# A change to a kernel

A Trainium2 kernel in raw Bass. Each change is traced through the code before it is run; then its result is given, and at the end why.

## The inputs

From the reference program:

~~~python
D_MODEL = 1024
BATCH = 1
SEQ = 256
DEPTH = 2
N_MIXERS = 2
DN_HEADS = 8
DN_HEAD_DIM = 128
DN_DIM = DN_HEADS * DN_HEAD_DIM
DN_CONV = 4
DN_CHUNK = 64
DN_IN = 4 * DN_DIM + 2 * DN_HEADS
MB_HEADS = 8
MB_HEAD_DIM = D_MODEL // MB_HEADS
MB_DIM = MB_HEADS * MB_HEAD_DIM
MB_BLOCK = 256
MB_TOPK = 3
MB_QCHUNK = 16
D_FF = 4 * D_MODEL
RMS_EPS = 1e-6
N_DN_LAYERS = (DEPTH + 1) // 2
N_MB_LAYERS = DEPTH // 2
DEPTH_2 = 1
CHUNK = 64
Q_BLOCK = 128
MEM_LEN = 256
HEAD_DIM = 64
BR_W = 512
N_BRANCH = 4
A_HEADS = BR_W // (2 * HEAD_DIM)
F_HEADS = BR_W // HEAD_DIM
CONV_W = BR_W
CONV_K = 31
SC_W = BR_W
SC_K = 3
IN_COLS = 3 * BR_W + (3 * BR_W + F_HEADS) + 2 * CONV_W + 3 * SC_W
X_HEADS = 4
X_HEAD_DIM = 128
X_W = X_HEADS * X_HEAD_DIM
D_FF_2 = 2816
FFN_K = 3
EPS = 1e-6
_drawn_inputs = setup_inputs
def setup_inputs(seed=0):
    out = dict(first_inputs(seed))
    for name, value in second_inputs(seed + 1).items():
        if name != "x":
            out[name + "_2"] = value
    return out
def setup_inputs(seed=0):
    import zlib
    import numpy as np
    out = dict(_drawn_inputs(seed))
    spreads = {}
    factors = {'dn_out_norm_g': 3.51,
     'b_fgt_2': 33.992,
     'lam_q1_2': 7.963,
     'lam_k1_2': 5.698,
     'lam_k2_2': 5.034,
     'diff_norm_2': 2.888,
     'b_glu_2': 8.0,
     'conv_dw_b_2': 4.078,
     'conv_ln_g_2': 2.929,
     'conv_ln_b_2': 8.0,
     'b_gate_2': 8.0,
     'ffn_dw_b_2': 3.634,
     'mlp_norm_g': 2.805}
    for name, (base, spread) in spreads.items():
        noise = np.random.default_rng([zlib.crc32(name.encode()), seed]).standard_normal(out[name].shape)
        drawn = base * np.exp(spread * noise) if base else spread * noise
        out[name] = __import__('jax').numpy.asarray(drawn.astype(out[name].dtype))
    for name, factor in factors.items():
        out[name] = (out[name] * factor).astype(out[name].dtype)
    return out
~~~

## The kernel

This version passes the check below. Parts that the changes do not touch are left out, as marked.

~~~python
from contextlib import ExitStack
import concourse.bass as bass
from concourse import mybir
F32 = mybir.dt.float32
F32R = mybir.dt.float32r
I32 = mybir.dt.int32
ALU = mybir.AluOpType
ACT = mybir.ActivationFunctionType
AX = mybir.AxisListType.X
P = 128
T = 256
NT = T // P
D = 1024
KT = D // P
RING = 4
RAW = 2
AHEAD = 3
UNIT = 2048
# ... lines 19 to 21 left out
    def __init__(self, sem, value, step=0):
        self.sem, self.value, self.step = sem, value, step
        self.done = (sem, value)
    def at(self, i):
        return self.value + self.step * i if self.step else self.value
class Signal:
    def __init__(self, sem):
        self.sem, self.count = sem, 0
    def next(self):
        self.count += 1
        return Mark(self.sem, self.count)
    def many(self, n):
        return [self.next() for _ in range(n)]
    def loop(self, iterations, n):
        out = [Mark(self.sem, self.count + k + 1, n) for k in range(n)]
        self.count += n * iterations
        return out
class Use:
    def __init__(self, bank, n, step=0):
        self.bank, self.n, self.step, self.ps = bank, n, step, bank.ps
        self.filled, self.freed = bank.filled, bank.freed
        self.done = (bank.freed, n + 1)
# ... lines 44 to 47 left out
        self.ps, self.filled, self.freed, self.count = ps, filled, freed, 0
# ... lines 49 to 57 left out
        self.sem, self.n = sem, 0
# ... lines 59 to 71 left out
    def __init__(self, U, use=None, dst=None, tokens=False, scale=1.0, uses=None):
        self.U, self.use, self.dst, self.tokens, self.scale, self.uses = U, use, dst, tokens, scale, uses
class Norm:
    def __init__(self, act_tile, dve_before, dve_after, pool_tile, g, pe=None, act_parts=None, dve_parts=None,
                 parts=None, ready=None, pe_tile=None, act_part=None, dve_part=None, dve_half=None, hi=None):
        self.act_tile, self.dve_before, self.dve_after = act_tile, dve_before, dve_after
# ... lines 78 to 81 left out
        self.hi = hi
# ... lines 83 to 88 left out
        self.max, self.normalise, self.scaled, self.y_lo = max, normalise, scaled, y_lo
        self.root = root
def build(nc, A, out):
    ctx = ExitStack()
    with ctx:
        def sb(name, shape, dt=F32, c=ctx):
            return c.enter_context(nc.sbuf_tensor(name, shape, dt))
        def sem(name):
            return ctx.enter_context(nc.semaphore(name))
        raw = sb("raw", [P, RAW, UNIT])
        whi = sb("whi", [P, RING, UNIT], F32R)
        wlo = sb("wlo", [P, RING, UNIT], F32R)
# ... lines 101 to 104 left out
        hid_flat = [sb(n_, [P, 4 * T + 32], F32R) for n_ in ("hhi", "hlo")]
        hhi, hlo = (b_[:, at_:at_ + 4 * T].rearrange("p (a b t) -> p a b t", a=2, b=2)
# ... lines 107 to 132 left out
        for b in range(8):
            ps = ctx.enter_context(nc.psum_tensor(f"bank{b}", [P, 512], F32))
            banks.append(Bank(ps, sem(f"filled{b}"), sem(f"freed{b}")))
        G, O = banks[:4], banks[4:]
        raw_in = [sem(f"raw_in{s}") for s in range(RAW)]
        hi_ready, lo_ready, unit_begun = sem("hi_ready"), sem("lo_ready"), sem("unit_begun")
# ... lines 139 to 143 left out
        hid_sq = Signal(sem("hid_sq"))
# ... lines 145 to 147 left out
        hid_lo = Signal(sem("hid_lo"))
# ... lines 149 to 164 left out
        def f32(ap):
            return ap.bitcast(F32)
# ... lines 167 to 190 left out
        def load(sp, U, src, n=0, i=0):
            s = U % RAW
            if U >= RAW:
                sp.wait_ge(lo_ready, at_unit(U - RAW + 1, n, i))
# ... lines 195 to 198 left out
        def split_hi(act, U, n=0, i=0):
            V = U + AHEAD
            if not n and V >= total_units:
                return
            s = V % RING
            r = V % RAW
            act.wait_ge(raw_in[r], 16 * (V // RAW + 1) + (16 * (n // RAW) * i if n else 0))
            if V >= RING:
                act.wait_ge(unit_begun, at_unit(V - RING + 2, n, i))
            nc.scalar.activation(whi[:, s, :], raw[:, r, :], ACT.Copy).then_inc(hi_ready, 1)
        def split_lo(dve, U, n=0, i=0):
            V = U + AHEAD
            if not n and V >= total_units:
                return
            s = V % RING
# ... lines 214 to 219 stand in the diff
            for half, arrived in ((0, first_in), (1, raw_in[0])):
                sp.dma_start(raw[:, 0, FIRST[half]].rearrange("p (k n) -> p k n", k=KT // 2),
                             src[:, 4 * half:4 * half + 4, :]).then_inc(arrived, 16)
        def first_split_hi(act, half):
            act.wait_ge(raw_in[0] if half else first_in, 16)
            nc.scalar.activation(whi[:, 0, FIRST[half]], raw[:, 0, FIRST[half]], ACT.Copy)\
                .then_inc(hi_ready if half else first_hi.sem, 1)
        def first_split_lo(dve, half):
            if half:
                dve.wait_ge(hi_ready, 1)
            else:
                dve.wait_ge(first_hi.sem, first_hi.value)
            nc.vector.tensor_tensor(wlo[:, 0, FIRST[half]], raw[:, 0, FIRST[half]], f32(whi[:, 0, FIRST[half]]),
                                    ALU.subtract).then_inc(lo_ready if half else first_lo.sem, 1)
        def first_product(pe, use, norm):
            wh, wl = wview(whi, 0, KT), wview(wlo, 0, KT)
            pe.wait_ge(use.freed, use.n)
            for half in range(2):
                tiles = [(f, k) for f in range(2) for k in range(4 * half, 4 * half + 4)]
                for q in (half, 2 + half):
                    pe.wait_ge(norm.hi[q].sem, norm.hi[q].value)
                if half:
                    pe.wait_ge(hi_ready, 1)
# ... lines 243 to 250 left out
                if half:
                    pe.wait_ge(lo_ready, 1)
# ... lines 253 to 279 left out
        def narrow_copy(act, use, n):
            act.wait_ge(use.filled, use.n + 1)
            nc.scalar.activation(head_rows[0:n, 0:T], use.ps[0:n, 0:T], ACT.Copy).then_inc(use.freed, 1)
# ... lines 283 to 291 left out
        def after_norm_product(pe, use, wh, wl, ahi, alo, norm):
            def product(f, k, w, x, start=False, stop=False):
                return pe.matmul(use.ps[:, f * T:(f + 1) * T], w[:, k, f * P:(f + 1) * P], x[:, k, :], start=start,
                                 stop=stop, skip_group_check=True)
            for half in range(2):
                tiles = [(f, k) for f in range(2) for k in range(4 * half, 4 * half + 4)]
                for q in (half, 2 + half):
                    pe.wait_ge(norm.hi[q].sem, norm.hi[q].value)
# ... lines 300 to 309 left out
        def gemm_features(pe, U, use, ahi, alo, n=0, i=0, kts=KT, wk0=0, begins=True, norm=None):
            s = U % RING
            pe.wait_ge(lo_ready, at_unit(U + 1, n, i))
# ... lines 313 to 326 left out
        def wide_features(pe, U, uses, n=0, i=0, norm=None, between=None):
            s = U % RING
            pe.wait_ge(lo_ready, at_unit(U + 1, n, i))
# ... lines 330 to 336 left out
            if norm:
                for half in range(2):
                    for q in (half, 2 + half):
                        pe.wait_ge(norm.hi[q].sem, norm.hi[q].value)
# ... lines 341 to 368 left out
        def copy_low(act, dst, uses, copied, i=0, f=None):
# ... lines 370 to 378 left out
        def add_low(dve, dst, uses, copied, i=0, f=None):
            for f in range(2) if f is None else [f]:
                part = dst[:, f * T:(f + 1) * T]
                dve.wait_ge(copied[f].sem, copied[f].at(i))
                nc.vector.tensor_tensor(part, uses[f].ps[:, 0:T], part, ALU.add).then_inc(uses[f].freed, 1)
        def features_part(pe, U, use, ahi, alo, first, last):
            s = U % RING
            if first == 0:
                pe.wait_ge(lo_ready, U + 1)
# ... lines 388 to 397 left out
        def tile_product(pe, U, tok, norm, t):
            s = U % RING
            if t == 0:
                pe.wait_ge(lo_ready, U + 1)
# ... lines 402 to 405 left out
            for half in range(2):
                pe.wait_ge(norm.hi[2 * t + half].sem, norm.hi[2 * t + half].value)
# ... lines 408 to 413 left out
            for half in range(2):
                part = norm.parts[2 * t + half]
# ... lines 416 to 442 left out
        def gemm_tokens(pe, U, use, ahi, alo, between=None):
# ... lines 444 to 457 left out
        def gemm_rows(pe, U, uses, ahi, alo, first=False, last=False, n=0, i=0):
# ... lines 459 to 475 left out
        def gemm_rows_by_tile(pe, Us, uses, operands, ready, first=False, between=None, late=None):
            for t in range(NT):
                ts = slice(t * P, (t + 1) * P)
                for n, U in enumerate(Us):
# ... lines 480 to 486 left out
                    for k in range(2):
                        if late and t == 0 and n == len(Us) - 1:
                            pe.wait_ge(late[k].sem, late[k].value)
                        for c in range(2):
# ... lines 491 to 493 left out
                            done = n == len(Us) - 1 and k == 1
# ... lines 495 to 567 left out
        def load_gain(pool, g, units=0):
# ... lines 569 to 601 left out
        def transposed_norm(src, g_ap, src_ready, dst_hi, dst_lo, spread=None):
# ... lines 603 to 607 left out
            hi = x_hi.many(4)
# ... lines 609 to 622 left out
            def dve_after(dve, t):
                for k in range(2):
                    dve_half(dve, t, k)
# ... lines 626 to 638 left out
            def part(dst, q):
# ... lines 640 to 670 left out
        def add_normed_rows(uses, g_ap):
# ... lines 672 to 681 left out
            def dve_before(dve, t):
                gain_loaded(dve, g)
                for k in range(2):
                    use, squared = uses[2 * t + k], r.ss[2 * t + k]
                    if k:
                        dve_mean_square(dve, r, t)
                    dve.wait_ge(squared.sem, squared.value)
                    nc.vector.tensor_tensor(norm_x[:, t, HALF[k]], use.ps[:, :], gain_buf(g)[:, HALF[k]], ALU.mult)\
                        .then_inc(use.freed, 1)
            def dve_after(dve, t):
                for use in uses[2 * t:2 * t + 2]:
                    dve.wait_ge(use.freed, use.n + 1)
                dve.wait_ge(r.rs[t].sem, r.rs[t].value)
                for k in range(2):
                    nc.vector.scalar_tensor_tensor(h[:, t, HALF[k]], norm_x[:, t, HALF[k]],
                                                   nrs[:, r.c + t:r.c + t + 1], h[:, t, HALF[k]],
                                                   ALU.mult, ALU.add).then_inc(marks[2 * t + k].sem, 1)
            return Norm(act_tile, dve_before, dve_after, lambda pool, t: pool_root(pool, r, t), g,
                        ready=lambda t, k: marks[2 * t + k].done)
        def norm_in_place(src_ready, g_ap):
# ... lines 702 to 709 left out
            def dve_after(dve, t):
                dve.wait_ge(r.rs[t].sem, r.rs[t].value)
                gain_loaded(dve, g)
                for k in range(2):
                    nc.vector.scalar_tensor_tensor(h[:, t, HALF[k]], h[:, t, HALF[k]],
                                                   nrs[:, r.c + t:r.c + t + 1], gain_buf(g)[:, HALF[k]],
                                                   ALU.mult, ALU.mult).then_inc(marks[2 * t + k].sem, 1)
# ... lines 717 to 729 left out
        def dve_tiles(dve, *chain):
            for t in range(NT):
                dve_tile_of(dve, t, *chain)
# ... lines 733 to 744 left out
        def dve_hand_over(dve, add, norm, last, kv=None):
# ... lines 746 to 797 left out
        def mlp(up, down, norm):
# ... lines 799 to 818 left out
            def act_a(act, U, p_, uses, hi_, re_, copied, n=0, i=0):
# ... lines 820 to 823 left out
                nc.scalar.activation(hid_r[:, p_, :], hid_r[:, p_, :], ACT.Relu).then_inc(re_.sem, 1)
# ... lines 825 to 838 left out
            def pe_f(pe):
# ... lines 840 to 843 left out
                with pe.Fori(0, loop) as i:
                    wide_features(pe, L[0], ul[0], 4, i)
                    pe.wait_ge(hid_lo.sem, lo_s[1].value + 2 * i)
# ... lines 847 to 851 left out
                pe.wait_ge(hid_lo.sem, lo_s[1].value + 2 * loop)
# ... lines 853 to 919 left out
        def deltanet_in(norm):
            W = A["dn_w_in"][0]
            units = [unit(features(W, 256 * u)) for u in range(12)]
# ... lines 923 to 928 left out
            first_tap, silus = a2d.many(12), Signal(sem("dn_silu")).many(12)
            squares = Signal(sem("dn_square")).many(8)
            al, e1, e2, l1 = Signal(sem("dn_scalar_act")).many(4)
            z_d, u_d, g_d = Signal(sem("dn_scalar_dve")).many(3)
            roots = dict(zip((1, 0), Signal(sem("dn_root")).many(2)))
            gates_spread = Signal(sem("dn_gates_spread")).many(4)
# ... lines 935 to 945 left out
            def act_square_sums(act, x):
                act.wait_ge(uss[x].filled, uss[x].n + 1)
                nc.scalar.activation(sum_rows[x], uss[x].ps[:, :], ACT.Copy).then_inc(uss[x].freed, 1)
# ... lines 949 to 955 left out
            def pe_in(pe):
                for u in range(12):
                    if u == 0:
                        first_product(pe, uses[0], norm)
# ... lines 960 to 968 stand in the diff
                        pe_square_sums(pe, 1)
                        pe.wait_ge(tables_built, 1)
                        pe.wait_ge(g_d.sem, g_d.value)
# ... lines 972 to 984 left out
            def act_square(act, u):
                act.wait_ge(silus[u].sem, silus[u].value)
                s2 = slice(2 * u, 2 * u + 2)
# ... lines 988 to 998 stand in the diff
                    for f in range(2):
                        ft = 2 * u + f
                        ins = nc.scalar.activation(qkv[:, ft, :], uses[u].ps[:, f * T:(f + 1) * T], ACT.Copy,
# ... lines 1002 to 1059 left out
            def dve_square_means(dve, x):
                dve.wait_ge(ust[x].filled, ust[x].n + 1)
                turned = ust[x].ps[:, :].rearrange("p (j t c r) -> p j t c r", j=2, t=NT, c=4)
                heads = msn[:, 16 * x:16 * x + 16].rearrange("p (t c j) -> p j t c", t=NT, c=4)
# ... lines 1064 to 1096 left out
        def deltanet_chains(proj):
# ... lines 1098 to 1118 left out
            moved, cleared = Signal(sem("dn_block_moved")).many(4), Signal(sem("dn_block_cleared")).many(4)
            blocks_turned = Signal(sem("dn_blocks_turned"))
            turned = [blocks_turned.many(4) for s in range(5)]
            nbk_d = Signal(sem("dn_nbk")).next()
            egc_a, kl_a = Signal(sem("dn_decay")).many(2)
            kdec_d = Signal(sem("dn_decay_dve")).next()
            rq_d = Signal(sem("dn_query_roots")).next()
            keys_spread = Signal(sem("dn_keys_spread")).many(4)
            keys_staged, keys_hi = (Signal(sem(n_)).next() for n_ in ("dn_keys_staged", "dn_keys_hi"))
            ident_in = Signal(sem("dn_ident_in")).many(4)
            b_done = Signal(sem("dn_b_done")).many(4)
            z_silu = Signal(sem("dn_z_silu")).next()
            o_ss, o_ms, o_rt = (Signal(sem(n_)).many(2) for n_ in ("dn_o_squares", "dn_o_means", "dn_o_roots"))
            on_d = [Signal(sem(f"dn_on{g}")).many(2) for g in range(2)]
            y_hi, y_lo = ([Signal(sem(f"dn_y_{w}{g}")).many(2) for g in range(2)] for w in ("hi", "lo"))
            q_d = Signal(sem("dn_qs")).many(2)
# ... lines 1135 to 1324 left out
            def act_key_rows(act):
                act.wait_ge(uT.filled, uT.n + 1)
                nc.scalar.activation(row_parts[:, 0:P], uT.ps[:, 0:P], ACT.Copy).then_inc(keys_hi.sem, 1)
            def act_ident(act, c):
                act.wait_ge(uG[c].freed, uG[c].n + 1)
                nc.scalar.activation(xt[c][:, :, 0:64], bc3(block_ident, 4), ACT.Copy).then_inc(ident_in[c].sem, 1)
            def act_turned(act, c, use):
                act.wait_ge(use.filled, use.n + 1)
                nc.scalar.activation(flat(xi_[c]), use.ps[:, 0:256], ACT.Copy).then_inc(use.freed, 1)
# ... lines 1334 to 1356 left out
            def act_levels(act):
                for s in range(6):
                    for c in range(4):
# ... lines 1360 to 1362 left out
                        nc.scalar.activation(flat(yb_[c])[rows], use.ps[rows, 0:256], ACT.Copy).then_inc(use.freed, 1)
# ... lines 1364 to 1375 left out
            def act_copy(act, dst, use):
                act.wait_ge(use.filled, use.n + 1)
                nc.scalar.activation(flat(dst), use.ps[:, :], ACT.Copy).then_inc(use.freed, 1)
# ... lines 1379 to 1384 left out
            def act_output(act):
# ... lines 1386 to 1410 left out
                for g in range(2):
                    for pr in range(2):
                        act.wait_ge(uY[g][pr].freed, uY[g][pr].n + 1)
                        nc.scalar.activation(parts[g][pr][0], ytmp(g, pr), ACT.Copy).then_inc(y_hi[g][pr].sem, 1)
# ... lines 1415 to 1436 left out
            def dve_key_rows(dve):
                dve.wait_ge(keys_hi.sem, keys_hi.value)
                nc.vector.tensor_tensor(row_parts[32:48, 0:P], uT.ps[32:48, 0:P], f32(row_parts[32:48, 0:P]),
                                        ALU.subtract).then_inc(uT.freed, 1)
# ... lines 1441 to 1491 left out
            def dve_levels(dve):
# ... lines 1493 to 1500 left out
                for s in range(6):
# ... lines 1502 to 1513 left out
                            move_block(c - 1)
                    if s < 4:
# ... lines 1516 to 1523 stand in the diff
                    n = 4 * g + hd
                    ins = nc.vector.tensor_scalar(vb[g][t][:, hd, :], blk(uV[g][t], hd), beta[:, t, n:n + 1], None, ALU.mult)
                ins.then_inc(uV[g][t].freed, 1)
            def dve_output(dve):
# ... lines 1528 to 1566 left out
                for n in range(5):
# ... lines 1568 to 1578 left out
                    if n:
                        g, pr = pairs_[n - 1]
                        dve.wait_ge(y_hi[g][pr].sem, y_hi[g][pr].value)
                        nc.vector.tensor_tensor(parts[g][pr][1], ytmp(g, pr), f32(parts[g][pr][0]), ALU.subtract)\
                            .then_inc(y_lo[g][pr].sem, 1)
# ... lines 1584 to 1592 left out
            def pool_f(pool):
                for g in range(2):
                    hs = slice(4 * g, 4 * g + 4)
# ... lines 1596 to 1598 left out
            return Part(pe=pe_f, act=act_f, dve=dve_f, pool=pool_f, on_d=on_d[0], y=y_lo, parts=parts[0] + parts[1],
                        pe_turn=pool_first)
        def rows_gemm(W, operands, ready, inner=None):
# ... lines 1602 to 1605 left out
            def pe_f(pe):
# ... lines 1607 to 1609 left out
                    gemm_rows(pe, us[k], acc, *operands[k], first=(k == 0))
                if inner:
                    inner.pe(pe)
# ... lines 1613 to 1629 stand in the diff
            return ap.rearrange("p (f t) -> p f t", f=2)
        def block_of(W, c0, bank, dst=None, tokens=False, scale=1.0, row=0):
            return Block(U=unit(features(W, c0, row)), use=bank.use(), dst=dst, tokens=tokens, scale=scale)
# ... lines 1633 to 1637 left out
        def block_copy(act, b):
            act.wait_ge(b.use.filled, b.use.n + 1)
            nc.scalar.activation(b.dst, b.use.ps[:, :], ACT.Copy, scale=b.scale).then_inc(b.use.freed, 1)
# ... lines 1641 to 1649 left out
        def attend(e, q_use, k_use, v_use, q, k, v, n_lane, kind, slopes=None, ydst=None,
# ... lines 1651 to 1765 left out
            def act_turn(act, lanes=range(n_lane)):
                for x in [x for x in t_lanes if x in lanes]:
                    act.wait_ge(ut[x].filled, ut[x].n + 1)
                    nc.scalar.activation(buf[x], ut[x].ps[:, 0:W_], ACT.Copy).then_inc(ut[x].freed, 1)
# ... lines 1770 to 1896 left out
        def attention_dve(dve, a, e):
            if e == a.e + 1:
                a.max(dve)
            elif e == a.e + 2:
                a.normalise(dve)
            elif e == a.e + 4:
                (a.scaled if a.diff else a.y_lo)(dve)
            elif e == a.e + 5 and a.diff:
                a.y_lo(dve)
# ... lines 1906 to 1913 left out
        def moba(norm, WO):
            W = A["mb_w_in"][0]
# ... lines 1916 to 1922 left out
            heads = []
# ... lines 1924 to 1978 left out
        def forget_gates(norm):
            un, ug, uc, ur = O[0].use(), O[0].use(), O[1].use(), O[2].use()
            rows_staged, rows_hi, row_select = (Signal(sem(n_)).next() for n_ in
# ... lines 1982 to 2010 left out
            def dve_f(dve):
# ... lines 2012 to 2037 left out
                nc.vector.tensor_tensor(lf, lt[0], lt[3], ALU.subtract).then_inc(f_d.sem, 1)
# ... lines 2039 to 2052 left out
            def act_rows(act):
                act.wait_ge(ur.filled, ur.n + 1)
                nc.scalar.activation(row_parts[:, :], ur.ps[:, 0:T], ACT.Copy, scale=-1.0).then_inc(rows_hi.sem, 1)
# ... lines 2056 to 2060 left out
            def act_select(act):
                nc.scalar.activation(gate_rows, row_of[:, 0:8].unsqueeze(2).broadcast_to((P, 8, P)),
                                     ACT.Copy).then_inc(row_select.sem, 1)
            return Part(rows=(pe_rows, act_rows, dve_rows, act_select, ur, row_select), pe=pe_f, act=act_f, dve=dve_f, pe_cum=pe_cum, dve_cum=dve_cum, uc=uc, pe_turn=pe_turn,
                        act_copy=act_copy)
        def block2(norm, gates0):
            W = A["w_in_2"][0]
# ... lines 2068 to 2074 left out
            CONV, SHORT, TRIO, MIX = 0, 4, 10, 22
            LN = MIX + 7
# ... lines 2077 to 2089 left out
            ys_d, ys_h, ys_lo = (Signal(sem(n_)).next() for n_ in ("short_f32", "short_hi", "short_lo"))
# ... lines 2091 to 2121 left out
            def dve_short_lo(dve):
                dve.wait_ge(ys_h.sem, ys_h.value)
                nc.vector.tensor_tensor(blo[:, 12:16, :].rearrange("p f t -> p (f t)"), sbb,
                                        f32(bhi[:, 12:16, :].rearrange("p f t -> p (f t)")),
                                        ALU.subtract).then_inc(ys_lo.sem, 1)
# ... lines 2127 to 2138 left out
            def dve_glu(dve, j):
                b, fs = S[CONV + 2 + j], slice(2 * j, 2 * j + 2)
# ... lines 2141 to 2144 left out
            for n in range(4):
                base = 0 if n < 2 else 1536
                for j in range(3):
                    S.append(block_of(W, base + 512 * j + 256 * (n % 2), bank(), trio_views(n)[j], j == 2,
                                      0.125 if j == 0 else 1.0))
# ... lines 2150 to 2156 stand in the diff
            y_conv = tap_done.many(len(taps))[-1]
            u_ready = Signal(sem("conv_u_ready")).many(2)
            def dve_taps(dve, n):
                if n == 0:
                    dve.wait_ge(u_ready[1].sem, u_ready[1].value)
                for j, f in taps[quota[n]:quota[n + 1]]:
# ... lines 2163 to 2178 left out
            added = Signal(sem("branch_added"))
            prods, hi_m, lo_m = [added.many(1) for j in range(4)], [], []
            sg = [[common[:, 0:512], common[:, 512:1024]], [common[:, 1024:1536], common[:, 6776:7288]]]
            macc = [common[:, 7288:7800]] + [common[:, 1024 + 512 * j:1536 + 512 * j] for j in range(1, 4)]
            heads, acc, gate_uses, ln = [], [], {}, []
            gate_at, branch_at, rows_at = {}, {}, {}
# ... lines 2185 to 2188 left out
            for item in order:
                norm_bank()
                if isinstance(item, tuple):
# ... lines 2192 to 2195 left out
                    continue
                if item == 0:
                    for n in range(4):
# ... lines 2199 to 2202 left out
                        heads.append(attend(
# ... lines 2204 to 2210 left out
                            ydst=(lambda part, _, n=n: (bhi, blo)[part][:, 2 * n:2 * n + 2, :].rearrange(
                                "p f t -> p (f t)")) if diff else
                            (lambda part, p_, m=m: (bhi, blo)[part][:, 4 + 2 * m + p_, :])))
# ... lines 2214 to 2220 stand in the diff
                    S.append(block_of(WG, D * g + 256 * j, bank()))
                    gate_uses[j, g] = S[-1].use
                if j in (1, 2):
                    if j == 1:
                        acc.extend(b.use() for b in O)
                    rows_at[len(S)] = j - 1
# ... lines 2227 to 2234 stand in the diff
            r_p = Signal(sem("conv_root")).next()
            r_d, n_d, s_a, y_lo = (Signal(sem(n_)).next()
                                   for n_ in ("conv_root_diag", "conv_normed", "conv_hi", "conv_lo"))
# ... lines 2238 to 2289 left out
            def act_silu(act):
# ... lines 2291 to 2296 left out
                nc.scalar.activation(bhi[:, 8:12, :], conv_y, ACT.Copy).then_inc(s_a.sem, 1)
            def dve_lo(dve):
                dve.wait_ge(s_a.sem, s_a.value)
                nc.vector.tensor_tensor(blo[:, 8:12, :], conv_y, f32(bhi[:, 8:12, :]), ALU.subtract)\
                    .then_inc(y_lo.sem, 1)
            branch_ready = [heads[0].ready + heads[1].ready, heads[2].ready + heads[3].ready,
                            [y_lo.done], [ys_lo.done]]
            def act_gate(act, e):
# ... lines 2305 to 2307 left out
                if g > 1 or j > 1:
                    m = prods[j + 2][0] if j < 2 else prods[j - 2][2 if g > 1 else 0]
                    act.wait_ge(m.sem, m.value)
                for f in range(2):
                    c = 8 * g + 2 * j + f
                    ins = nc.scalar.activation(sg[j % 2][g % 2][:, f * T:(f + 1) * T], use.ps[:, f * T:(f + 1) * T],
# ... lines 2314 to 2319 stand in the diff
                for place, c in enumerate(BRANCHES[b]):
                    n = 2 * b + c
                    p_ = 2 * b + place
# ... lines 2323 to 2328 stand in the diff
                    nc.vector.tensor_tensor(sg_, uses[c].ps[:, :], sg_, ALU.mult).then_inc(uses[c].freed, 1)
                    dve.wait_ge(uses[c].freed, uses[c].n + 1)
                    if p_ == 1:
                        dve.wait_ge(uses[0].freed, uses[0].n + 1)
                    else:
                        dve.wait_ge(prods[j][p_ - 2].sem, prods[j][p_ - 2].value)
                    nc.vector.tensor_tensor(macc[j], macc[j], sg_, ALU.add).then_inc(prods[j][p_ - 1].sem, 1)
            def pe_f(pe):
                for e, b in enumerate(S):
                    if e in rows_at:
                        j = rows_at[e]
                        pe.wait_ge(lo_m[j].sem, lo_m[j].value)
                        gemm_rows(pe, b.U, acc, hhi[:, j % 2], hlo[:, j % 2], first=(j == 0))
                    elif e in branch_at:
                        j, half = branch_at[e]
# ... lines 2344 to 2350 left out
                    else:
                        late = [a for a in heads if a.diff and e == a.e + 3]
                        block_product(pe, b, norm=None if e else norm,
                                      between=(lambda pe: late[0].turn(pe, [2])) if late else None)
# ... lines 2355 to 2362 left out
                    for a in heads:
                        attention_pe(pe, a, e)
                    if e == LN:
                        pe_mean(pe)
                    elif e == LN + 2:
                        pe_var(pe)
# ... lines 2369 to 2375 stand in the diff
                        attention_act_early(act, a, e)
                    split_hi(act, b.U)
                    for a in heads:
                        attention_act_late(act, a, e)
                    if e == LN + 5:
# ... lines 2381 to 2397 left out
                    elif e == TRIO + 4:
                        gates0.rows[3](act)
                    if e == TRIO + 1:
# ... lines 2401 to 2407 stand in the diff
                            .then_inc(hi_m[j].sem, 1)
                split_hi(act, last_rows[0])
# ... lines 2410 to 2421 stand in the diff
                        dve_short_lo(dve)
                    if e == LN + 3:
                        dve_var(dve)
                    if CONV + 2 <= e < SHORT:
                        dve_glu(dve, e - CONV - 2)
                    elif SHORT + 4 <= e < TRIO:
# ... lines 2428 to 2433 stand in the diff
                        gates0.dve_cum(dve)
                    elif e == SHORT + 5:
                        gates0.rows[2](dve)
                    if SHORT <= e < LN - 1:
                        dve_taps(dve, e - SHORT)
                    if e == LN + 1:
# ... lines 2440 to 2446 stand in the diff
                                                f32(hhi[:, j % 2].rearrange("p k n -> p (k n)")),
                                                ALU.subtract).then_inc(lo_m[j].sem, 1)
                split_lo(dve, last_rows[0])
            def pool_f(pool):
# ... lines 2451 to 2457 left out
                heads[0].root(pool)
                heads[1].root(pool)
                pool_root(pool)
            return Part(pe=pe_f, act=act_f, dve=dve_f, pool=pool_f, acc=acc, last=last_rows[1])
        def memory_block(j, norm):
# ... lines 2463 to 2467 left out
            def act_f(act):
                act.wait_ge(b.use.filled, b.use.n + 1)
                dst = xk[:, 2 * j:2 * j + 2, :] if j < 2 else xv[:, :, 256 * (j - 2):256 * (j - 1)]
                nc.scalar.activation(dst, two(b.use.ps[:, :]), ACT.Copy).then_inc(b.use.freed, 1)
            return Part(pe=pe_f, act=act_f, last=b.use, y=b.U)
        def cross_attention(norm, kv):
            W = A["w_xq_2"][0]
# ... lines 2475 to 2497 left out
            def act_f(act):
                split_hi(act, blocks[0].U)
# ... lines 2500 to 2507 left out
                split_hi(act, blocks[1].U)
                a.y_hi(act, [1])
            def dve_f(dve):
                split_lo(dve, blocks[0].U)
                a.max(dve, FIRST_LANES)
                a.normalise(dve, FIRST_LANES)
# ... lines 2514 to 2521 stand in the diff
        def conv_mlp(norm):
            W, WD = A["w_up_2"][0], A["w_down_2"][0]
            FF = WD.shape[0]
# ... lines 2525 to 2567 left out
            def act_hi(act, b, i):
                act.wait_ge(b.pr.sem, b.pr.at(i))
                nc.scalar.activation(hhi[:, b.p].rearrange("p k n -> p (k n)"), prod[b.p], ACT.Copy)\
                    .then_inc(b.hi.sem, 1)
# ... lines 2572 to 2589 left out
            def dve_block(dve, b, i):
# ... lines 2591 to 2593 left out
                dve.wait_ge(b.hi.sem, b.hi.at(i))
                nc.vector.tensor_tensor(hlo[:, b.p].rearrange("p k n -> p (k n)"), prod[b.p],
                                                    f32(hhi[:, b.p].rearrange("p k n -> p (k n)")),
                                                    ALU.subtract).then_inc(b.lo.sem, 1)
# ... lines 2598 to 2631 left out
            z_y, z_mid, z_pr, z_hi, z_lo = (Signal(sem(f"ffn_last_{n_}")).many(2)
# ... lines 2633 to 2636 left out
            def pe_last(pe):
                wide_features(pe, z.us[0], z.uses[0])
                sl_ = z.us[1] % RING
                pe.wait_ge(lo_ready, z.us[1] + 1)
# ... lines 2641 to 2649 left out
            def act_last(act):
# ... lines 2651 to 2656 left out
                for f in range(2):
                    act.wait_ge(z_pr[f].sem, z_pr[f].value)
                    nc.scalar.activation(hhi[:, z.p, f, :], z_part(prod[z.p], f), ACT.Copy).then_inc(z_hi[f].sem, 1)
# ... lines 2660 to 2672 left out
            def dve_last_lo(dve, f):
                dve.wait_ge(z_hi[f].sem, z_hi[f].value)
                nc.vector.tensor_tensor(hlo[:, z.p, f, :], z_part(prod[z.p], f), f32(hhi[:, z.p, f, :]), ALU.subtract)\
                    .then_inc(z_lo[f].sem, 1)
# ... lines 2677 to 2687 left out
            def pe_f(pe):
# ... lines 2689 to 2691 left out
                pe.wait_ge(b0.lo.sem, b0.lo.value)
                gemm_rows(pe, d0, acc, hhi[:, 0], hlo[:, 0], first=True)
                with pe.Fori(0, loop) as i:
                    for k in range(4):
                        pe_block(pe, lb[k], i)
                        pe.wait_ge(hid_lo.sem, b1.lo.value + k + 4 * i)
                        q = (k + 1) % 2
                        gemm_rows(pe, L[3 * k + 2], acc, hhi[:, q], hlo[:, q], n=12, i=i)
                prev = hid_lo.sem, b1.lo.value + 4 * loop
# ... lines 2701 to 2746 left out
        def narrow(n, loaded, hi_m, lo_m):
            def act_f(act):
                act.wait_ge(loaded, 16)
                act.wait_ge(narrow_padded, 1)
                nc.scalar.activation(smh[:, :, 0:n], smr[:, :, 0:n], ACT.Copy).then_inc(hi_m.sem, 1)
            def dve_f(dve):
                dve.wait_ge(hi_m.sem, hi_m.value)
                nc.vector.tensor_tensor(sml[:, :, 0:n], smr[:, :, 0:n], f32(smh[:, :, 0:n]),
                                        ALU.subtract).then_inc(lo_m.sem, 1)
            return Part(act=act_f, dve=dve_f)
        def turned_constants():
# ... lines 2758 to 2765 left out
            def act_f(act):
# ... lines 2767 to 2769 left out
                nc.scalar.activation(fc[:, 3 * P:3 * P + g_rows[3]], use.ps[:, 3 * P:3 * P + g_rows[3]],
                                     ACT.Copy).then_inc(use.freed, 1)
# ... lines 2772 to 2787 left out
        def pool_load_memory(pool):
            done = chains_dn.on_d[1]
            pool.wait_ge(done.sem, done.value)
# ... lines 2791 to 2816 left out
        sm1, sm_lo = sm_hi.next(), Signal(sem("narrow_lo_1")).next()
        sm2, sm_lo2 = sm_hi.next(), Signal(sem("narrow_lo_2")).next()
        def pairs(n):
            return [(bhi[:, 2 * k:2 * k + 2, :], blo[:, 2 * k:2 * k + 2, :]) for k in range(n)]
        constants = turned_constants()
# ... lines 2822 to 2845 left out
        fg_weights = narrow(8, fg_in, sm2, sm_lo2)
# ... lines 2847 to 2883 left out
        def _(act):
# ... lines 2885 to 2895 left out
            split_hi(act, -2)
            split_hi(act, -1)
            constants.act(act)
# ... lines 2899 to 2905 left out
            act_hand_over(act, norm_mlp1, block1.last)
            mlp1.act(act)
            act_tiles(act, norm_final, norm_mix)
# ... lines 2909 to 2921 stand in the diff
            out_cross.act(act)
            act_hand_over_of_two(act, add_cross, norm_ffn, out_cross.last)
            ffn.act(act)
            act_tiles(act, out_rows)
        @block.vector
        def _(dve):
            norm_dn.dve_before(dve, 0)
            norm_dn.dve_half(dve, 0, 0)
            norm_dn.dve_before(dve, 1)
            norm_dn.dve_half(dve, 0, 1)
            norm_dn.dve_after(dve, 1)
# ... lines 2933 to 2939 left out
            split_lo(dve, -2)
            split_lo(dve, -1)
            constants.dve(dve)
# ... lines 2943 to 2953 left out
            norm_mix.dve_before(dve, 0)
            add_mlp1.dve_before(dve, 1)
            norm_mix.dve_after(dve, 0)
# ... lines 2957 to 2968 stand in the diff
            cross.dve(dve)
            out_cross.dve(dve)
            dve_hand_over_of_two(dve, add_cross, norm_ffn, out_cross.last)
            ffn.dve(dve)
            dve_tiles(dve, out_rows)
# ... lines 2974 to 3090 left out
~~~

## The check

Each version is built for the chip and then run in the instruction-level simulator with its race detector on. The run must end, and the outputs must be finite and agree with the reference within bounds. A version can fail by a data race, a semaphore race, a deadlock, NaN or inf, wrong values, a read of memory that it has not written, or a refusal by the build. The simulator fills memory that was never written with NaN and refuses most reads of bytes that still belong to an earlier tile. The race detector takes semaphore waits and drains, with what follows from them, as order. Queue order serves between TensorE's matmuls and transposes, except in the row-tile case below; on another engine it does not order a compute instruction's write after an earlier compute instruction's read, whatever the distance. It also counts as data races, when nothing orders them, two engines on one PSUM bank and 32-partition quadrant, reads included; two matmuls from different row tiles of one tiling mode into one bank and quadrant; and two Pool instructions in which different Q7 cores both read or both write the same 16 partitions, the cores being counted from each operand's start partition. A wait on an engine's compute instruction covers its earlier compute instructions. Most reads of SBUF or PSUM bytes last written under another tensor's name are refused, padding included.

## Change 1, to the kernel above

~~~diff
--- before.py
+++ after.py
@@ -214,6 +214,13 @@
             dve.wait_ge(hi_ready, at_unit(V + 1, n, i))
             nc.vector.tensor_tensor(wlo[:, s, :], raw[:, V % RAW, :], f32(whi[:, s, :]),
                                     ALU.subtract).then_inc(lo_ready, 1)
+        def split_lo_half(dve, U, half):
+            V = U + AHEAD
+            s, part = V % RING, slice(half * UNIT // 2, (half + 1) * UNIT // 2)
+            dve.wait_ge(hi_ready, V + 1)
+            ins = nc.vector.tensor_tensor(wlo[:, s, part], raw[:, V % RAW, part], f32(whi[:, s, part]), ALU.subtract)
+            if half:
+                ins.then_inc(lo_ready, 1)
         first_in, first_hi, first_lo = sem("first_in"), Signal(sem("first_hi")).next(), Signal(sem("first_lo")).next()
         FIRST = [slice(0, UNIT // 2), slice(UNIT // 2, UNIT)]
         def first_load(sp, src):
@@ -960,9 +967,9 @@
                     else:
                         gemm_features(pe, units[u], uses[u], xhi, xlo)
                     if u == 0:
-                        constants.pe(pe)
                         pe.wait_ge(sm_lo.sem, sm_lo.value)
                         narrow_product(pe, una)
+                        constants.pe(pe)
                     elif u == 2:
                         narrow_turn(pe, una, uba, 16)
                     elif u == 9:
@@ -988,11 +995,11 @@
                 nc.scalar.activation(sq[:, s2, :], qkv[:, s2, :], ACT.Square).then_inc(squares[u].sem, 1)
             def act_in(act):
                 for u in range(12):
-                    split_hi(act, units[u])
                     if u >= 10:
                         act_square_sums(act, 11 - u)
                     if u == 1:
                         narrow_copy(act, una, 16)
+                    split_hi(act, units[u])
                     if u:
                         finish_unit(act, u - 1)
                     act.wait_ge(uses[u].filled, uses[u].n + 1)
@@ -1516,8 +1523,8 @@
                         turn(s, 3)
                     elif s == 4:
                         move_block(3)
-                    if s < 2:
-                        split_lo(dve, z[s].U)
+                    if s < 4:
+                        split_lo_half(dve, z[s // 2].U, s % 2)
             def dve_values(dve, g, t):
                 dve.wait_ge(uV[g][t].filled, uV[g][t].n + 1)
                 for hd in range(4):
@@ -1613,17 +1620,20 @@
                 gemm_rows_by_tile(pe, us[early:], acc, operands[early:], ready[early:], first=(early == 0))
             def act_f(act):
                 for k, u in enumerate(us[:-1]):
-                    split_hi(act, u)
                     if inner and k == 0:
                         act_tiles(act, inner)
-                    elif inner and k == 1:
+                    split_hi(act, u)
+                    if inner and k == 1:
                         inner.act_parts(act)
             def dve_f(dve):
                 for k, u in enumerate(us[:-1]):
+                    if inner and k == 0:
+                        for t in range(NT):
+                            inner.dve_before(dve, t)
+                        for t in range(NT):
+                            inner.dve_after(dve, t)
                     split_lo(dve, u)
-                    if inner and k == 0:
-                        dve_tiles(dve, inner)
-                    elif inner and k == 1:
+                    if inner and k == 1:
                         inner.dve_parts(dve)
             return Part(pe=pe_f, act=act_f, dve=dve_f, acc=acc, last=us[-1])
         def two(ap):
@@ -2150,7 +2160,7 @@
             assert len(S) == MIX
             scores_at = [TRIO + 2 + 3 * n for n in range(4)]
             taps = [(j, f) for j in range(31) for f in range(4)]
-            quota = [7, 7, 7, 7, 5, 5] + [0, 7, 9] + [1, 4, 8] + [1, 4, 8] + [2, 4, 7] + [5, 6, 5, 5, 5, 5]
+            quota = [7, 7, 7, 7, 5, 5] + [0, 9, 2] + [4, 8, 2] + [4, 8, 2] + [4, 8, 2] + [4, 7, 6, 6, 5, 5]
             quota = [sum(quota[:n]) for n in range(len(quota) + 1)]
             assert len(quota) == LN - SHORT and quota[-1] == len(taps)
             tap_done = Signal(sem("conv_tap"))
@@ -2214,7 +2224,7 @@
                 branch_at[len(S)] = (item, 0)
                 S.append(Block(U=unit(features(WB, 256 * item)), uses=[G[2].use(), bank().use()]))
             for j in range(4):
-                prods[j] += added.many(2)
+                prods[j] += added.many(2 if j < 3 else 1)
                 for g in (2, 3):
                     norm_bank()
                     gate_at[len(S)] = (j, g)
@@ -2227,8 +2237,9 @@
                     S.append(Block(U=unit(rows(WO, 256 * (j - 1)))))
                 branch_at[len(S)] = (j, 1)
                 S.append(Block(U=unit(features(WB, 256 * j, row=D)), uses=[G[3].use(), bank().use()]))
-                hi_m.append(hid_sq.next())
-                lo_m.append(hid_lo.next())
+                if j < 3:
+                    hi_m.append(hid_sq.next())
+                    lo_m.append(hid_lo.next())
             last_rows = [unit(rows(WO, 256 * 2)), unit(rows(WO, 256 * 3))]
             um, uvv, ur = ln
             sq_a = a2t.next()
@@ -2314,6 +2325,27 @@
                                                ACT.Sigmoid, bias=b_gate[:, c:c + 1])
                 ins.then_inc(use.freed, 1)
             BRANCHES = [(0, 1), (1, 0)]
+            last_product, last_sum, last_hi, last_lo = (Signal(sem(f"mix_last_{n_}")).many(2)
+                                                        for n_ in ("product", "sum", "hi", "lo"))
+            def last_part(ap, f):
+                return ap[:, f * T:(f + 1) * T]
+            def dve_last_sum(dve, use, sg_):
+                dve.wait_ge(prods[3][1].sem, prods[3][1].value)
+                for f in range(2):
+                    ins = nc.vector.tensor_tensor(last_part(sg_, f), last_part(use.ps, f), last_part(sg_, f), ALU.mult)
+                    ins.then_inc(last_product[f].sem, 1)
+                    dve.wait_ge(last_product[f].sem, last_product[f].value)
+                    nc.vector.tensor_tensor(last_part(macc[3], f), last_part(macc[3], f), last_part(sg_, f), ALU.add)\
+                        .then_inc(last_sum[f].sem, 1)
+            def act_last_hi(act):
+                for f in range(2):
+                    act.wait_ge(last_sum[f].sem, last_sum[f].value)
+                    nc.scalar.activation(hhi[:, 1, f, :], last_part(macc[3], f), ACT.Copy).then_inc(last_hi[f].sem, 1)
+            def dve_last_lo(dve, use):
+                for f in range(2):
+                    dve.wait_ge(last_hi[f].sem, last_hi[f].value)
+                    nc.vector.tensor_tensor(hlo[:, 1, f, :], last_part(macc[3], f), f32(hhi[:, 1, f, :]), ALU.subtract)\
+                        .then_inc(last_lo[f].sem, 1)
             def dve_branches(dve, e):
                 j, b = branch_at[e]
                 uses = S[e].uses
@@ -2323,6 +2355,9 @@
                     gate, sg_ = gate_uses[j, n], sg[j % 2][c]
                     dve.wait_ge(uses[c].filled, uses[c].n + 1)
                     dve.wait_ge(gate.freed, gate.n + 1)
+                    if j == 3 and p_ == 3:
+                        dve_last_sum(dve, uses[c], sg_)
+                        continue
                     if p_ == 0:
                         nc.vector.tensor_tensor(macc[j], uses[c].ps[:, :], sg_, ALU.mult).then_inc(uses[c].freed, 1)
                         continue
@@ -2369,7 +2404,7 @@
                     elif e == LN + 4:
                         pe_spread(pe)
                 gemm_rows_by_tile(pe, last_rows, acc, [(hhi[:, p_], hlo[:, p_]) for p_ in range(2)],
-                                  [[x.done] for x in lo_m[2:]])
+                                  [[lo_m[2].done], []], late=last_lo)
             def act_f(act):
                 for e, b in enumerate(S):
                     for a in heads:
@@ -2401,7 +2436,9 @@
                         act_short_hi(act)
                     if e == LN + 2:
                         act_square(act)
-                    if e in branch_at and branch_at[e][1]:
+                    if branch_at.get(e) == (3, 1):
+                        act_last_hi(act)
+                    elif e in branch_at and branch_at[e][1]:
                         j = branch_at[e][0]
                         act.wait_ge(prods[j][2].sem, prods[j][2].value)
                         nc.scalar.activation(hhi[:, j % 2].rearrange("p k n -> p (k n)"), macc[j], ACT.Copy)\
@@ -2410,12 +2447,17 @@
             def dve_f(dve):
                 for e, b in enumerate(S):
                     for a in heads:
-                        attention_dve(dve, a, e)
+                        if e == a.e + 2:
+                            a.normalise(dve)
+                    for a in heads:
+                        if e != a.e + 2:
+                            attention_dve(dve, a, e)
                     if e == LN + 5:
                         dve_norm(dve)
                     elif e == LN + 6:
                         dve_lo(dve)
-                    split_lo(dve, b.U)
+                    if e != LN + 4:
+                        split_lo(dve, b.U)
                     if e == TRIO:
                         dve_short_conv(dve)
                     elif e == TRIO + 2:
@@ -2428,6 +2470,8 @@
                         dve_short_product(dve, e - SHORT - 4)
                     elif e in branch_at:
                         dve_branches(dve, e)
+                    if e == LN + 4:
+                        split_lo(dve, b.U)
                     if e == CONV + 2:
                         gates0.dve(dve)
                     elif e == SHORT + 2:
@@ -2440,7 +2484,9 @@
                         dve_centre(dve)
                     elif e == LN + 3:
                         dve_root_diag(dve)
-                    if e in branch_at and branch_at[e][1]:
+                    if branch_at.get(e) == (3, 1):
+                        dve_last_lo(dve, b.uses[0])
+                    elif e in branch_at and branch_at[e][1]:
                         j = branch_at[e][0]
                         dve.wait_ge(hi_m[j].sem, hi_m[j].value)
                         nc.vector.tensor_tensor(hlo[:, j % 2].rearrange("p k n -> p (k n)"), macc[j],
@@ -2514,8 +2560,8 @@
                 a.max(dve, LAST_LANES)
                 a.normalise(dve, LAST_LANES)
                 a.y_lo(dve, [0])
+                a.y_lo(dve, [1])
                 split_lo(dve, blocks[1].U)
-                a.y_lo(dve, [1])
             def pe_ahead(pe):
                 tile_product(pe, blocks[0].U, tok, norm, 0)
             return Part(pe=pe_f, act=act_f, dve=dve_f, ready=[[r] for r in a.ready], ahead=pe_ahead)
@@ -2909,13 +2955,13 @@
             split_hi(act, mlp1.last)
             norm_mix.act_part(act, 0)
             norm_mix.act_part(act, 1)
+            fg_weights.act(act)
             split_hi(act, kv2.y)
             kv2.act(act)
             norm_mix.act_part(act, 2)
             norm_mix.act_part(act, 3)
             split_hi(act, kv3.y)
             kv3.act(act)
-            fg_weights.act(act)
             mix.act(act)
             act_hand_over_of_two(act, add_mix, norm_cross, mix.last)
             cross.act(act)
@@ -2957,12 +3003,12 @@
             dve_tile_of(dve, 1, norm_final, norm_mix)
             norm_mix.dve_part(dve, 0)
             norm_mix.dve_part(dve, 1)
+            fg_weights.dve(dve)
             split_lo(dve, mlp1.last)
             split_lo(dve, kv2.y)
             norm_mix.dve_part(dve, 2)
             norm_mix.dve_part(dve, 3)
             split_lo(dve, kv3.y)
-            fg_weights.dve(dve)
             dve.wait_ge(causal_mask.sem, causal_mask.value)
             mix.dve(dve)
             dve_hand_over_of_two(dve, add_mix, norm_cross, mix.last)
~~~

### Trace

1. Hunks in order.
 - `split_lo_half`: a half-width `wlo` write, with `lo_ready` raised only on half 1.
 - `pe_in`: `constants.pe` moves behind `narrow_product`.
 - `act_in`: `split_hi` moves behind `act_square_sums` and `narrow_copy`.
 - `dve_levels`: two units are split as four halves over s = 0..3.
 - `rows_gemm`: the inner norm goes ahead of the splits, with both `dve_before` ahead of both `dve_after`.
 - `quota`: new numbers.
 - `prods[3]` loses one mark; `hi_m`/`lo_m` have three entries.
 - New `last_product/sum/hi/lo` signals and four helpers, over `macc[3]`, `hhi[:, 1]`, `hlo[:, 1]` and the PSUM of `uses[0]` (G[3]).
 - `dve_branches`: `continue` for j = 3, p_ = 3.
 - `gemm_rows_by_tile`: gets `late=last_lo`.
 - `act_f`/`dve_f` of block2: new branches, `normalise` first, and the split at LN + 4 moved.
 - Cross: `y_lo [1]` before the last split.
 - `fg_weights` moves earlier on ScalarE and VectorE.

2. `split_lo_half`. For U, V = U + 3; half 0 covers columns 0..1023 and half 1 covers 1024..2047. Can PE read half 0 early? Both wait on `hi_ready` V + 1, and only half 1 does `ins.then_inc(lo_ready, 1)`; a wait on it covers the earlier VectorE instruction. `z[s // 2]`, `s % 2` gives z0 h0, z0 h1, z1 h0, z1 h1, so each unit raises `lo_ready` once and in order. The operands are legal SBUF slices. The count closes.

3. `pe_in` order. Could `narrow_product` wait for something that waits for `constants.pe`? `sm_lo` is raised by the narrow `dve_f`, after its `act_f`. Where those stand against `constants.act(act)` and `constants.dve(dve)` is in left-out lines (2885 to 2895, 2899 to 2905, 2933 to 2939 and 2943 to 2953). That place stays open, with no fault shown.

4. `act_in`. At u = 1, `narrow_copy` waits for `una` filled, which PE issues after unit 0. PE's unit 0 needs splits made before this loop, not the split for unit 4 that act now issues later. At u = 10 the wait is on `uss[1]`, produced at PE's u = 9; the `split_hi` issued at u = 10 serves unit 13, three ahead. No cycle appears in the printed lines.

5. `rows_gemm`. The delayed split at k = 0 prepares unit us[0] + 3, while PE's leading products use units already split. `dve_before` for t = 0 and 1 precedes both `dve_after`; the Norm writes `norm_x[:, t, ...]` per tile, so tile 1 does not overwrite tile 0. Which Norm is `inner` is left out.

6. `quota` arithmetic. 38 + 11 + 14 + 14 + 14 + 33 = 124 = 31·4. There are 6 + 3·4 + 6 = 24 entries, 25 after accumulation; LN - SHORT = 29 - 4 = 25. Both asserts hold.

7. Counts on `added`, `hid_sq`, `hid_lo`. `prods[3]` has marks [0] and [1]. For j = 3: p_ = 1 raises [0], p_ = 2 raises [1], and p_ = 3 takes the new path. `act_gate` reads `prods[j - 2][2]` only for j = 2, 3, that is prods[0] and prods[1], which have three. `hi_m`/`lo_m` of j = 3 are neither allocated nor raised, so later marks on `hid_sq` and `hid_lo` stay consistent.

8. Data order of the last block. `dve_last_sum` waits on `prods[3][1]`, multiplies half f, waits on `last_product[f]`, adds, and raises `last_sum[f]`. `act_last_hi` waits on that, and `dve_last_lo` on `last_hi[f]`. Is `hhi[:, 1]` still being read by the j = 1 row product? PE issues that product before the (3, 1) branch product, whose `filled` VectorE waits for before `last_sum`. TensorE completes matmuls in program order, as the Trainium skill states in its matmul page, so the overwrite is ordered. PE then waits on `late[k]` = `last_lo[k]` at t = 0, n = 1 before reading either half. Closed.

9. Bank release in the new path. `BRANCHES[1] = (1, 0)`, so for j = 3, b = 1 the order is place 0 → c = 1, p_ = 2, and place 1 → c = 0, p_ = 3. `uses[0]` is `G[3].use()`. Before the change, p_ = 3 ran `nc.vector.tensor_tensor(sg_, uses[c].ps[:, :], sg_, ALU.mult).then_inc(uses[c].freed, 1)`. Now `dve_last_sum(dve, uses[c], sg_)` runs, then `continue`. Does any line of it raise `use.freed`? Its multiplies raise `last_product[f].sem`, and its adds raise `last_sum[f].sem`. `dve_last_lo(dve, use)` accepts `b.uses[0]` but never mentions `use`: its instructions raise only `last_lo[f].sem`. `act_last_hi` raises `last_hi`. The helpers are printed whole, so the release of G[3] for this use is absent.

10. Consequence. Let this use have n = m: PE waited for freed ≥ m and filled the bank. The release should bring freed to m + 1; it stays at m. The next `G[3].use()` has n = m + 1, and the protocol is `pe.wait_ge(use.freed, use.n)`, as in `first_product`. That wait needs m + 1, and the raise for n = m + 1 itself can only follow its own fill. Nothing else printed raises that semaphore for this use. After block2 come norm_cross, cross attention, conv_mlp and its wide products, with `G` as half of the eight banks; their bank choices are left out, but a later use of G[3] is very likely. PE then waits for ever, and VectorE and ScalarE wait behind it.

11. Remaining places. The LN + 4 split is delayed past `dve_branches`, but the branch at e uses units split three iterations earlier. In cross, `y_lo [1]` waits for `y_hi [1]`, which follows `split_hi(blocks[1].U)`; that unit's load needs `lo_ready` from two units before, already raised. `normalise` first only permutes different heads. For `fg_weights`, act precedes dve, and the `kv2` split follows on both engines. None adds a cycle in printed code.

12. Weighing. The data path of the split last block is ordered, but the G[3] release is lost on every schedule. The forecast is a hang at the next use of that bank, ahead of any wrong value; the unseen `constants` order would also end as a hang.

Verdict before the run: it deadlocks (chance of passing: 6 in 100).

### Result

The version deadlocked.

~~~text
DeadlockException: Deadlock detected!
simulate(): machine quiescent with 53 timeline(s) still parked — deadlock:
  core 0 I-11270: parked on SemWait { wait: SyncWait { sync_type: semaphore, id: 107, ant_name: Some("freed3"), wait_mode: sem_ge_imm, wait_value: Some(52), wait_reg: None }, receive_overhead_ns: 29 }
  core 0 I-11289:
~~~

## Trying a fix

Step 9 found this fault. `freed3` belongs to G[3]; the first printed wait needs 52, and the release missing from `dve_last_sum` most likely leaves 51. The second line is cut. The repair must raise `use.freed` once, after both multiplies have read the bank.

~~~diff
--- before.py
+++ after.py
@@ -2334,6 +2334,7 @@
                 for f in range(2):
                     ins = nc.vector.tensor_tensor(last_part(sg_, f), last_part(use.ps, f), last_part(sg_, f), ALU.mult)
-                    ins.then_inc(last_product[f].sem, 1)
-                    dve.wait_ge(last_product[f].sem, last_product[f].value)
+                    done = use.done if f else last_product[f].done
+                    ins.then_inc(done[0], 1)
+                    dve.wait_ge(done[0], done[1])
                     nc.vector.tensor_tensor(last_part(macc[3], f), last_part(macc[3], f), last_part(sg_, f), ALU.add)\
                         .then_inc(last_sum[f].sem, 1)
~~~

The second multiply is the last reader of the bank. It now brings `freed` to `use.n + 1`, and a wait on it covers the first multiply. The following add still waits for its product, by the pattern that `dve_branches` already uses. `last_product[1]` merely stays unused. The next raise of `freed3` follows a new fill, so no semaphore race appears. A second fault in left-out lines, such as the moved `constants.pe`, is the remaining risk. Chance of passing: 88 in 100.

The patched version passed the check.

The pass confirms that one raise of G[3]'s `freed` behind the second multiply was all the check missed; the patched version was not run on a chip. The patch cures the fault. It keeps the overlap of the halves and undoes no part of the change, and each add still waits for its own product only. Two leftovers can be tidied: the second mark of `last_product`, and the `use` that `dve_last_lo` takes and never reads.

## Why change 1 failed

The deciding rule comes from the code: a wait for a count that nothing raises never ends, so each use of a bank that a later use or wait counts on must add one to its `freed`. Before the change, `.then_inc(uses[c].freed, 1)` on the full-width multiply did so for this use too. A chip would hang as well: the Trainium skill's hang page lists an unsatisfiable set of semaphore waits as a usual cause.

The trace in hindsight. Steps 9 and 10 decided it. Recounted: the taps sum to 124 over 24 entries, 25 after accumulation, as LN - SHORT = 29 - 4; `prods[3]` has two marks; the four half splits give two `lo_ready` raises.

The result settles step 10's doubt whether bank 3 is used again: a wait on its semaphore is parked. Step 3 rested on left-out lines and step 5 left `inner` unseen. The patched version leaves both places unchanged and passes, so neither fails the check. The trace named no second fault, and the pass shows that the check finds none.

To carry over. When a change replaces an instruction that carried a bank's release with a helper on a new path, list each semaphore the old instruction raised and find the line on the new path, in the helper or after it, that raises it. A parameter that the helper takes and never uses is a place to look.
